# A change to a kernel

A Trainium2 kernel in raw Bass. Each change is traced through the code before it is run; then its result is given, and at the end why.

## The inputs

From the reference program:

~~~python
D_MODEL = 1024
BATCH = 1
SEQ = 512
DEPTH = 2
CHUNK = 128
SGU_GROUPS = 8
SGU_WIDTH = D_MODEL
SGU_GROUP_DIM = SGU_WIDTH // SGU_GROUPS
SB_HEADS = 8
SB_HEAD_DIM = 128
SB_WIDTH = SB_HEADS * SB_HEAD_DIM
Q_BLOCK = 128
D_FF = 4 * D_MODEL
CONV_WIDTH = 3
N_MOD = 6
EPS = 1e-6
IN_COLS = 2 * SGU_WIDTH + 3 * SB_WIDTH + 2 * D_MODEL
kernel_name = "hybrid_sgu_stickbreaking_convffn_trunk"
_drawn_inputs = setup_inputs
def setup_inputs(seed: int = 0) -> dict:
    key = jax.random.key(seed)
    ks = jax.random.split(key, 20)
    L, D = DEPTH, D_MODEL
    nrm = lambda k, shape, sc: jax.random.normal(k, shape, jnp.float32) * sc
    return {
        "x": nrm(ks[0], (BATCH, SEQ, D), 1.0),
        "c": nrm(ks[1], (BATCH, D), 1.0),
        "w_ada": nrm(ks[2], (L, D, N_MOD * D), 0.1 * D ** -0.5),
        "b_ada": nrm(ks[3], (L, N_MOD * D), 0.05),
        "g_pre_mix": 1.0 + nrm(ks[4], (L, D), 0.05),
        "g_post_mix": 1.0 + nrm(ks[5], (L, D), 0.05),
        "g_pre_ffn": 1.0 + nrm(ks[6], (L, D), 0.05),
        "g_post_ffn": 1.0 + nrm(ks[7], (L, D), 0.05),
        "w_in": nrm(ks[8], (L, D, IN_COLS), D ** -0.5),
        "g_sgu": 1.0 + nrm(ks[9], (L, SGU_WIDTH), 0.05),
        "w_spatial": nrm(ks[10], (L, SGU_GROUPS, CHUNK, CHUNK), CHUNK ** -0.5),
        "b_spatial": 1.0 + nrm(ks[11], (L, SGU_GROUPS, CHUNK), 0.1),
        "w_a_out": nrm(ks[12], (L, SGU_WIDTH, D), SGU_WIDTH ** -0.5),
        "w_b_out": nrm(ks[13], (L, SB_WIDTH, D), SB_WIDTH ** -0.5),
        "w_o": nrm(ks[14], (L, D, D), D ** -0.5),
        "w_up": nrm(ks[15], (L, D, 2 * D_FF), D ** -0.5),
        "conv_w": nrm(ks[16], (L, CONV_WIDTH, 2 * D_FF), CONV_WIDTH ** -0.5),
        "conv_b": nrm(ks[17], (L, 2 * D_FF), 0.02),
        "w_down": nrm(ks[18], (L, D_FF, D), D_FF ** -0.5),
    }
def setup_inputs(seed=0):
    import zlib
    import numpy as np
    out = dict(_drawn_inputs(seed))
    spreads = {}
    factors = {}
    for name, (base, spread) in spreads.items():
        noise = np.random.default_rng([zlib.crc32(name.encode()), seed]).standard_normal(out[name].shape)
        drawn = base * np.exp(spread * noise) if base else spread * noise
        out[name] = __import__('jax').numpy.asarray(drawn.astype(out[name].dtype))
    for name, factor in factors.items():
        out[name] = (out[name] * factor).astype(out[name].dtype)
    return out
~~~

## The kernel

This version passes the check below. Parts that the changes do not touch are left out, as marked.

~~~python
from contextlib import ExitStack
import concourse.bass as bass
from concourse import mybir
F32 = mybir.dt.float32
F32R = mybir.dt.float32r
BF16 = mybir.dt.bfloat16
ALU = mybir.AluOpType
ACT = mybir.ActivationFunctionType
P = 128
D = 1024
S = 512
DEPTH = 2
KT = D // P
NC = S // P
HEADS = 8
DFF = 4 * D
QUARTERS = 4
PAIRS = DFF // P
SCALE = float(P) ** -0.5
EPS = 1e-6
HALF = S // 2
U_V = 0
U_U = U_V + KT
U_HEAD = U_U + KT
U_GA = U_HEAD + 4 * HEADS
U_GB = U_GA + KT
U_O = U_GB + 2 * KT
U_FFN = U_O + KT
UPQ = PAIRS // QUARTERS
FQ = 2 * UPQ + KT
UNITS = U_FFN + QUARTERS * FQ
RING = 4
RAW = 2
POSTED = {8: (0, 1, 2), 9: (3, 4, 5), 10: (6, 7)}
DN_ITEMS = (QUARTERS - 1) * KT + 12
def wo_item(k):
    if k < 4:
        return k, slice(0, S)
    return 4 + k % 4, half(0 if k < 8 else 1)
C_BADA = 0
C_GPREM = 48
C_GPOSTM = 56
C_GPREF = 64
C_GPOSTF = 72
C_GSGU = 80
C_CB = 88
C_CW = C_CB + 2 * PAIRS
COLS = C_CW + 3 * 2 * PAIRS
SHIFT_M, SCALE_M, GATE_M, SHIFT_F, SCALE_F, GATE_F = (8 * i for i in range(6))
MODS = 48
ADA_FIRST = 16
ADA_IN = MODS - ADA_FIRST
ADA_USES = ADA_IN + 1 + ADA_FIRST
def half(hf):
    return slice(hf * HALF, (hf + 1) * HALF)
def n_keys(j):
    return S - P * j
def build(nc, xT, cvec, w_stream, w_ada, cols_d, w_sp, b_sp, outT):
    with ExitStack() as ctx:
        def sb(name, shape, dt=F32):
            return ctx.enter_context(nc.sbuf_tensor(name, shape, dt))
        def sem(name):
            return ctx.enter_context(nc.semaphore(name))
        X = sb("X", [P, KT, S])
        HH, HL = sb("HH", [P, KT, S], F32R), sb("HL", [P, KT, S], F32R)
        AH, AL = sb("AH", [P, KT, S], F32R), sb("AL", [P, KT, S], F32R)
        OH, OL = sb("OH", [P, KT, S], F32R), sb("OL", [P, KT, S], F32R)
        M = sb("M", [P, KT, S])
        raw = sb("raw", [P, RAW, D])
        WH, WL = sb("WH", [P, RING, KT, P], F32R), sb("WL", [P, RING, KT, P], F32R)
        SC = sb("SC", [P, 14 * S], F32R)
        T = sb("T", [P, 5, S])
        ada = sb("ada", [P, D])
        cact = sb("cact", [P, D])
        cols = sb("cols", [P, DEPTH * COLS])
        mod = sb("mod", [P, DEPTH * MODS])
        acc = sb("acc", [P, ADA_FIRST])
        coef = sb("coef", [P, 3, KT])
# ... lines 79 to 89 left out
        SPH = {j: SC[:, off[j]:off[j] + n_keys(j)] for j in range(NC)}
        SPL = {j: SC[:, 1280 + off[j]:1280 + off[j] + n_keys(j)] for j in range(NC)}
        ATH = {j: SPH[0] if j == 0 else SC[:, 2560 + off[j] - S:2560 + off[j] - S + n_keys(j)] for j in range(NC)}
        ATL = {j: SPL[0] if j == 0 else SC[:, 3328 + off[j] - S:3328 + off[j] - S + n_keys(j)] for j in range(NC)}
        QH, QL, KH, KL, VH, VL = (SC[:, 4096 + S * i:4096 + S * (i + 1)] for i in range(6))
        WSH, WSL = SC[:, 0:D], SC[:, D:2 * D]
        M_tok = M[:, :, :].rearrange("p m t -> p (m t)").rearrange("p (c d) -> p c d", c=NC)
        ADA0 = [T[:, 0:2].rearrange("p a b -> p (a b)"), T[:, 3:5].rearrange("p a b -> p (a b)"), ada[:, :]]
        Y_BANKS, X_BANKS = (6, 5), (7, 6)
        GA_BANKS = (0, 1, 2, 4)
        GB_BANKS = (5, 6, 7, 3)
        ps = [ctx.enter_context(nc.psum_tensor(f"ps{i}", [P, S], F32)) for i in range(8)]
        w_landed = [sem(f"w_landed{i}") for i in range(RAW)]
        w_hi, w_split, unit_done = sem("w_hi"), sem("w_split"), sem("unit_done")
        half_done = sem("half_done")
        x_landed, cols_landed, c_landed = sem("x_landed"), sem("cols_landed"), sem("c_landed")
        ada_landed, ada_used, ada_first = sem("ada_landed"), sem("ada_used"), sem("ada_first")
        ada0_landed = [sem(f"ada0_landed{i}") for i in range(3)]
        c_ready = sem("c_ready")
        bsp_landed, ws_landed = sem("bsp_landed"), sem("ws_landed")
        pool_consts, dve_consts = sem("pool_consts"), sem("dve_consts")
        ws_split = sem("ws_split")
        xsq, xsum, xroot, x_inv, x_bc = (sem(n) for n in ("xsq", "xsum", "xroot", "x_inv", "x_bc"))
        xnorm, h_hi, h_ready = sem("xnorm"), sem("h_hi"), sem("h_ready")
        y_sq, y_acc, y_sum, y_tail = (sem(n) for n in ("y_sq", "y_acc", "y_sum", "y_tail"))
        y_root, y_inv, y_bc, x_new = (sem(n) for n in ("y_root", "y_inv", "y_bc", "x_new"))
        v_gelu, v_tr, v_copied = sem("v_gelu"), sem("v_tr"), sem("v_copied")
        ln_var, ln_root, vn_ready = sem("ln_var"), sem("ln_root"), sem("vn_ready")
# ... lines 118 to 126 left out
        tap2, conved, gelued, g_ready = sem("tap2"), sem("conved"), sem("gelued"), sem("g_ready")
        dn_added = sem("dn_added")
        out_landed = sem("out_landed")
        act_stage, dve_stage, pe_stage = sem("act_stage"), sem("dve_stage"), sem("pe_stage")
        block = ctx.enter_context(nc.Block())
        def next_layer(l, size, k):
            return nc.s_assert_within(l * size + k + size, size, DEPTH * size - 1,
                                      skip_runtime_bounds_check_because="only where l + 1 is a layer")
        def col(l, c):
            return cols[:, bass.ds(l * COLS + c, 1)]
        @block.sync
        def _(sp):
            sp.dma_start(X[:, :, :], xT).then_inc(x_landed, 16)
            for k in range(ADA_FIRST):
                if k >= 3:
                    sp.wait_ge(ada_first, k - 2)
                sp.dma_start(ADA0[k % 3], w_ada[k]).then_inc(ada0_landed[k % 3], 16)
                if k == 2:
                    for n in range(RAW):
                        sp.dma_start(raw[:, n], w_stream[n]).then_inc(w_landed[n], 16)
                if k == 9:
                    for n in range(RAW, RING):
                        sp.wait_ge(w_split, n - RAW + 1)
                        sp.dma_start(raw[:, n % RAW], w_stream[n]).then_inc(w_landed[n % RAW], 16)
            with sp.Fori(1, DEPTH * UNITS // RAW - 1) as i:
                for s in range(RAW):
                    sp.wait_ge(w_split, i * RAW + (s + 1))
                    sp.dma_start(raw[:, s], w_stream[bass.ds(i * RAW + (s + RAW), 1)].rearrange("o p n -> (o p) n")
                                 ).then_inc(w_landed[s], 16)
            final = DEPTH * 2 * 2 * KT
            sp.wait_ge(x_new, final + KT)
            sp.dma_start(outT[:, :, half(0)], X[:, :, half(0)]).then_inc(out_landed, 16)
            for m in range(0, KT, 2):
                sp.wait_ge(x_new, final + KT + (m + 2))
                sp.dma_start(outT[:, m:m + 2, half(1)], X[:, m:m + 2, half(1)]).then_inc(out_landed, 16)
            sp.wait_ge(out_landed, (1 + KT // 2) * 16)
        @block.gpsimd
        def _(pool):
# ... lines 165 to 168 left out
            nc.gpsimd.affine_select(out=diag[:, 0], in_=ones[:, :], pattern=[[-1, P]], compare_op=ALU.is_ge,
                                    fill=0.0, base=0, channel_multiplier=1).then_inc(pool_consts, 1)
            with pool.Fori(0, DEPTH * UNITS // RING) as i:
                for s in range(RING):
                    pool.wait_ge(w_hi, i * RING + (s + 1))
                    nc.gpsimd.tensor_tensor(WL[:, s].rearrange("p k n -> p (k n)"), raw[:, s % RAW],
                                            WH[:, s].rearrange("p k n -> p (k n)").bitcast(F32),
                                            ALU.subtract).then_inc(w_split, 1)
        @block.scalar
        def _(act):
            def split(l, i, n):
                act.wait_ge(w_landed[n % RAW], (l * (UNITS // RAW) + i * (RING // RAW) + (n // RAW + 1)) * 16)
                act.wait_ge(unit_done, l * UNITS + i * RING + (n + 1))
                nc.scalar.activation(WH[:, n % RING].rearrange("p k n -> p (k n)"), raw[:, n % RAW],
                                     ACT.Copy).then_inc(w_hi, 1)
            def ahead(l, i, base, s):
                split(l, i, base + s + RING)
            def ready(l, i, base, s):
                act.wait_ge(unit_done, l * UNITS + i * 4 + (base + s + 1 + RING))
            def load_ada(l, j):
                act.wait_ge(ada_used, l * ADA_USES + j + 2)
                act.dma_start(ada[:, :], w_ada[bass.ds(l * MODS + (j + ADA_FIRST), 1)].rearrange("o p n -> (o p) n")
                              ).then_inc(ada_landed, 16)
            def square(n, hf, ms):
                for m in ms:
                    act.wait_ge(x_new, (n * 2 + hf) * KT + (m + 1))
                    nc.scalar.activation(M[:, m, half(hf)], X[:, m, half(hf)], ACT.Square).then_inc(xsq, 1)
            def root(bank, hf, which, rooted):
                nc.scalar.activation(roots[:, which], ps[bank][:, hf * HALF:hf * HALF + 2], ACT.Sqrt,
                                     bias=eps[:, 0:1], scale=1.0 / D).then_inc(rooted, 1)
            def t_added(n, k):
                if k < 10:
                    act.wait_ge(y_acc, n * 8 + (k + 1))
                else:
                    act.wait_ge(y_tail, n * 4 + (k - 9))
            def x_root(n, hf):
                act.wait_ge(xsum, n * 2 + (hf + 1))
                root(X_BANKS[hf], hf, 0, xroot)
            def y_root_of(n, hf):
                if hf == 0:
                    act.wait_ge(y_sum, n + 1)
                else:
                    act.wait_ge(y_tail, n * 4 + 4)
                root(Y_BANKS[hf], hf, 1, y_root)
            def shifted(n, hf, between=None):
                for m in range(KT):
                    if m == 2 and between:
                        between()
                    act.wait_ge(xnorm, (n * 2 + hf) * KT + (m + 1))
                    nc.scalar.activation(HH[:, m, half(hf)], M[:, m, half(hf)], ACT.Identity,
                                         bias=coef[:, 2, m:m + 1]).then_inc(h_hi, 1)
            act.sem_inc(wo_evac, 2)
            act.dma_start(cact[:, :], cvec.to_broadcast([P, D])).then_inc(c_landed, 16)
            act.dma_start(cols[:, :], cols_d).then_inc(cols_landed, 16)
            act.wait_ge(c_landed, 16)
            nc.scalar.activation(cact[:, :], cact[:, :], ACT.Silu).then_inc(c_ready, 1)
            act.wait_ge(x_landed, 16)
            act.wait_ge(dve_consts, 1)
            square(0, 0, range(KT))
            x_root(0, 0)
            for n in range(RING):
                split(0, 0, n)
            shifted(0, 0)
            act.sem_inc(act_stage, 1)
            with act.Fori(0, DEPTH) as l:
                square(2 * l, 1, range(KT))
                x_root(2 * l, 1)
                shifted(2 * l, 1)
                act.wait_ge(ada_used, l * ADA_USES + 1)
                act.dma_start(ada[:, :], b_sp[bass.ds(l, 1)].to_broadcast([P, D])).then_inc(bsp_landed, 16)
                act.dma_start(T[:, 3:5], w_sp[bass.ds(l, 1)].rearrange("o p n -> (o p) n").rearrange(
                    "p (a b) -> p a b", a=2)).then_inc(ws_landed, 16)
                with act.Fori(0, KT // 4) as i:
                    for s in range(4):
                        ready(l, i, U_V, s)
                        act.wait_ge(v_tr, l * KT + i * 4 + (s + 1))
# ... lines 245 to 258 left out
                def exps(h, js):
                    for j in js:
                        act.wait_ge(arg_masked, l * 32 + h * 4 + (NC - j))
                        if j < 2:
                            act.wait_ge(attn_ready, l * 32 + h * 4 + (NC - j - 2))
                        nc.scalar.activation(T[:, 3 + j % 2, 0:n_keys(j)], ps[4 + j][:, 0:n_keys(j)],
                                             ACT.Exp).then_inc(attn32, 1)
# ... lines 266 to 333 left out
                def wo_out(k):
                    u, cols_ = wo_item(k)
                    if 4 <= k < 8:
                        act.wait_ge(half_done, l * 8 + (k - 4 + 1))
                    else:
                        ready(l, u // 4, U_O, u % 4)
                    t_added(2 * l, k)
                    nc.scalar.activation(T[:, k % 2, cols_], ps[k % 2][:, cols_], ACT.Square).then_inc(y_sq, 1)
                    nc.scalar.activation(M[:, u, cols_], ps[k % 2][:, cols_], ACT.Copy).then_inc(wo_evac, 1)
# ... lines 343 to 361 left out
                def tap(l, q, i, s):
                    tile = q * UPQ + i * 2 + (s // 2 + PAIRS * (s % 2))
                    act.wait_ge(g_ready, (l * QUARTERS + q) * UPQ + i * 2 + (s // 2 + 1))
                    nc.scalar.activation(T[:, s], ps[s][:, :], ACT.Identity, scale=col(l, tile + (C_CW + 4 * PAIRS)),
                                         bias=col(l, tile + C_CB)).then_inc(tap2, 1)
# ... lines 367 to 387 left out
                def dn_square(k):
                    u, cols_ = wo_item(k)
                    act.wait_ge(dn_added, l * DN_ITEMS + (DN_ITEMS - 12 + k + 1 + 2))
                    t_added(2 * l + 1, k)
                    nc.scalar.activation(T[:, k % 2, cols_], M[:, u, cols_], ACT.Square).then_inc(y_sq, 1)
# ... lines 393 to 404 left out
                with act.If(l < DEPTH - 1):
                    for k in (8, 9):
                        dn_square(k)
                        split(l + 1, 0, k - 8)
                        square(2 * l + 2, 0, POSTED[k])
                    dn_square(10)
                    square(2 * l + 2, 0, POSTED[10])
                    split(l + 1, 0, 2)
                    dn_square(11)
                    x_root(2 * l + 2, 0)
                    y_root_of(2 * l + 1, 1)
                    shifted(2 * l + 2, 0, lambda: split(l + 1, 0, 3))
                with act.Else():
                    for k in range(8, 12):
# ... lines 419 to 421 left out
        def _(dve):
            def ready(l, i, base, s):
                dve.wait_ge(unit_done, l * UNITS + i * 4 + (base + s + 1 + RING))
            def hi_lo(hi, lo, src, done):
                nc.vector.tensor_copy(hi, src)
                dve.drain()
                return nc.vector.tensor_tensor(lo, src, hi.bitcast(F32), ALU.subtract).then_inc(done, 1)
            def ada_unit(l, j):
                dve.wait_ge(ada_landed, l * MODS * 16 + (j + 1) * 16)
                nc.vector.tensor_tensor_reduce(out=ada[:, :], in0=ada[:, :], in1=cact[:, :], scale=1.0, scalar=0.0,
                                               op0=ALU.mult, op1=ALU.add, accum_out=acc[:, 0:1]).then_inc(ada_used, 1)
                dve.drain()
                nc.vector.tensor_tensor(mod[:, bass.ds(l * MODS + j + ADA_FIRST, 1)], acc[:, 0:1],
                                        col(l, j + (C_BADA + ADA_FIRST)), ALU.add)
                dve.drain()
            def modulation(sh, sc, g):
                nc.vector.tensor_copy(coef[:, 2], mod[:, bass.ds(sh, KT)])
                nc.vector.scalar_tensor_tensor(out=coef[:, 0], in0=mod[:, bass.ds(sc, KT)], scalar=1.0,
                                               in1=cols[:, bass.ds(g, KT)], op0=ALU.add, op1=ALU.mult)
                dve.drain()
            def inverse(which, rooted, inverted, count):
                dve.wait_ge(rooted, count)
                nc.vector.reciprocal(roots[:, which], roots[:, which])
                dve.drain()
                for c in range(2):
                    ins = nc.vector.tensor_scalar(diag[:, c], ident[:, :], roots[:, which, c:c + 1], None, ALU.mult)
                ins.then_inc(inverted, 1)
            def x_inverse(n, hf):
                inverse(0, xroot, x_inv, n * 2 + (hf + 1))
            def y_inverse(n, hf):
                inverse(1, y_root, y_inv, n * 2 + (hf + 1))
            def norm(n, hf, between={}):
                t = half(hf)
                def low(m):
                    dve.wait_ge(h_hi, (n * 2 + hf) * KT + (m + 1))
                    nc.vector.scalar_tensor_tensor(out=HL[:, m, t], in0=M[:, m, t],
                                                   scalar=coef[:, 2, m:m + 1],
                                                   in1=HH[:, m, t].bitcast(F32), op0=ALU.add, op1=ALU.subtract
                                                   ).then_inc(h_ready, 1)
                dve.wait_ge(x_bc, n * 2 + (hf + 1))
                for m in range(KT):
                    if m in between:
                        between[m]()
                    nc.vector.scalar_tensor_tensor(out=M[:, m, t], in0=X[:, m, t], scalar=coef[:, 0, m:m + 1],
                                                   in1=ps[X_BANKS[hf]][:, t], op0=ALU.mult, op1=ALU.mult
                                                   ).then_inc(xnorm, 1)
                    if m:
                        low(m - 1)
                low(KT - 1)
                dve.drain()
            def post_coef(l, which):
                gate, g = (GATE_F, C_GPOSTF) if which else (GATE_M, C_GPOSTM)
                nc.vector.scalar_tensor_tensor(out=coef[:, 1], in0=mod[:, bass.ds(l * MODS + gate, KT)], scalar=1.0,
                                               in1=cols[:, bass.ds(l * COLS + g, KT)], op0=ALU.add, op1=ALU.mult)
                dve.drain()
            def add_squares(n, k):
                _, cols_ = wo_item(k)
                dve.wait_ge(y_sq, n * 12 + (k + 1))
                nc.vector.tensor_tensor(T[:, 2, cols_], T[:, 2, cols_], T[:, k % 2, cols_], ALU.add
                                        ).then_inc(y_acc, 1)
                dve.drain()
            def post(n, hf, ms):
                t = half(hf)
                dve.wait_ge(y_bc, n * 2 + (hf + 1))
                for m in ms:
                    nc.vector.scalar_tensor_tensor(out=M[:, m, t], in0=M[:, m, t], scalar=coef[:, 1, m:m + 1],
                                                   in1=ps[Y_BANKS[hf]][:, t], op0=ALU.mult, op1=ALU.mult)
                dve.drain()
                for m in ms:
                    nc.vector.tensor_tensor(X[:, m, t], X[:, m, t], M[:, m, t], ALU.add).then_inc(x_new, 1)
            dve.sem_inc(ada_used, 1)
            dve.sem_inc(v_copied, 2)
            dve.sem_inc(a_ready, 4)
            dve.sem_inc(q_split, 1)
            dve.sem_inc(k_split, 1)
            dve.sem_inc(o_split, 1)
            dve.sem_inc(vb_split, 1)
            dve.sem_inc(ga_used, 4)
            dve.sem_inc(merged, 2)
            dve.sem_inc(conved, 4)
            dve.sem_inc(g_ready, 2)
            dve.sem_inc(dn_added, 2)
            dve.sem_inc(y_acc, 2)
            dve.wait_ge(pool_consts, 2)
            nc.vector.memset(eps[:, :], EPS)
            nc.vector.tensor_scalar(ntri[:, :], diag[:, 0], -1.0, None, ALU.mult)
            nc.vector.tensor_scalar(nones[:, :], ones[:, :], -1.0, None, ALU.mult)
            nc.vector.tensor_scalar(strict[:, :], diag[:, 0], -1.0, 1.0, ALU.mult, ALU.add)
            nc.vector.tensor_scalar(negm[:, :], diag[:, 0], -1e30, None, ALU.mult).then_inc(dve_consts, 1)
            dve.drain()
            dve.sem_inc(x_new, 2 * KT)
            dve.wait_ge(cols_landed, 16)
            dve.wait_ge(c_ready, 1)
            for k in range(ADA_FIRST):
                if k == 4:
                    x_inverse(0, 0)
                dve.wait_ge(ada0_landed[k % 3], 16 * (k // 3 + 1))
                nc.vector.tensor_tensor_reduce(out=ADA0[k % 3], in0=ADA0[k % 3], in1=cact[:, :], scale=1.0,
                                               scalar=0.0, op0=ALU.mult, op1=ALU.add,
                                               accum_out=acc[:, k:k + 1]).then_inc(ada_first, 1)
            dve.drain()
            nc.vector.tensor_tensor(mod[:, 0:ADA_FIRST], acc[:, :], cols[:, C_BADA:C_BADA + ADA_FIRST], ALU.add)
            dve.drain()
            modulation(SHIFT_M, SCALE_M, C_GPREM)
            dve.wait_ge(x_landed, 16)
            norm(0, 0)
            with dve.Fori(0, DEPTH) as l:
                with dve.If(l > 0):
                    for m in range(0, KT, 2):
                        post(2 * l - 1, 1, (m, m + 1))
                x_inverse(2 * l, 1)
                norm(2 * l, 1)
                dve.wait_ge(ws_landed, l * 16 + 16)
                nc.vector.tensor_tensor(diag[:, 0], strict[:, :], ident[:, :], ALU.add)
                dve.drain()
                ws = T[:, 3:5].rearrange("p a b -> p (a b)").rearrange("p (g t) -> p g t", g=KT)
                nc.vector.tensor_tensor(ws, ws, diag[:, 0].unsqueeze(1).to_broadcast([P, KT, P]), ALU.mult)
                dve.drain()
                hi_lo(WSH, WSL, T[:, 3:5].rearrange("p a b -> p (a b)"), ws_split)
                dve.drain()
                with dve.Fori(0, KT // 4) as i:
# ... lines 543 to 558 left out
                for c in range(NC):
                    nc.vector.tensor_scalar(M_tok[:, c], M_tok[:, c], mv[:, c, 0:1], rstd[:, c:c + 1], ALU.subtract,
                                            ALU.mult)
                dve.drain()
                for c in range(NC):
# ... lines 564 to 566 left out
                for c in range(NC):
                    src = M_tok[:, c].rearrange("p (g d) -> p g d", g=KT)
                    nc.vector.tensor_tensor(AL[:, :, c * P:(c + 1) * P], src,
                                            AH[:, :, c * P:(c + 1) * P].bitcast(F32),
                                            ALU.subtract).then_inc(vn_ready, 1)
                dve.wait_ge(bsp_landed, l * 16 + 16)
                dve.sem_inc(dve_stage, 1)
                with dve.Fori(0, KT // 4) as i:
                    for s in range(4):
# ... lines 576 to 581 left out
                        nc.vector.scalar_tensor_tensor(out=fc, in0=fc, scalar=col(l, g + C_GSGU), in1=bias,
                                                       op0=ALU.mult, op1=ALU.add)
                        dve.drain()
                        nc.vector.tensor_tensor(T[:, s], T[:, s], f, ALU.mult)
# ... lines 586 to 589 left out
                def attn(h, js):
                    for j in js:
                        n = n_keys(j)
                        dve.wait_ge(sfx, l * 32 + h * 4 + (NC - j))
                        nc.vector.tensor_tensor(ps[4 + j][:, 0:P], ps[4 + j][:, 0:P], negm[:, :],
                                                ALU.add).then_inc(arg_masked, 1)
                        dve.wait_ge(attn32, l * 32 + h * 4 + (NC - j))
                        hi_lo(ATH[j], ATL[j], T[:, 3 + j % 2, 0:n], attn_ready)
                def out_split(h):
                    dve.wait_ge(av_done, l * HEADS + h + 1)
                    hi_lo(OH[:, bass.ds(h, 1)].rearrange("p o t -> p (o t)"),
                          OL[:, bass.ds(h, 1)].rearrange("p o t -> p (o t)"), ps[3][:, :], o_split)
# ... lines 602 to 633 left out
                with dve.Fori(0, KT // 4) as i:
                    for s in range(4):
                        m = M[:, bass.ds(i * 4 + s, 1)].rearrange("p o t -> p (o t)")
                        dve.wait_ge(ga_sig, l * KT + i * 4 + (s + 1))
                        nc.vector.tensor_tensor(m, m, T[:, s], ALU.mult).then_inc(ga_used, 1)
                dve.drain()
                with dve.Fori(0, KT // 2) as i:
# ... lines 641 to 661 left out
                for ms in POSTED.values():
                    post(2 * l, 0, ms)
                x_inverse(2 * l + 1, 0)
                norm(2 * l + 1, 0, {2: lambda: y_inverse(2 * l, 1)})
                dve.wait_ge(wo_evac, l * 12 + (12 + 2))
                for m in range(0, KT, 2):
                    post(2 * l, 1, (m, m + 1))
                x_inverse(2 * l + 1, 1)
                norm(2 * l + 1, 1)
                def quarter(q, last):
                    with dve.Fori(0, UPQ // 2) as i:
                        for s in range(4):
                            tile = q * UPQ + i * 2 + (s // 2 + PAIRS * (s % 2))
                            dve.wait_ge(tap2, ((l * QUARTERS + q) * UPQ + i * 2) * 2 + (s + 1))
                            nc.vector.scalar_tensor_tensor(out=T[:, s, 1:S], in0=ps[s][:, 0:S - 1],
                                                           scalar=col(l, tile + (C_CW + 2 * PAIRS)), in1=T[:, s, 1:S],
                                                           op0=ALU.mult, op1=ALU.add)
                            dve.drain()
                            nc.vector.scalar_tensor_tensor(out=T[:, s, 2:S], in0=ps[s][:, 0:S - 2],
                                                           scalar=col(l, tile + C_CW), in1=T[:, s, 2:S],
                                                           op0=ALU.mult, op1=ALU.add).then_inc(conved, 1)
                            if s % 2:
                                g = i * 2 + s // 2
                                dve.drain()
                                dve.wait_ge(gelued, (l * QUARTERS + q) * UPQ + g + 1)
                                nc.vector.tensor_tensor(T[:, s], T[:, s - 1], T[:, s], ALU.mult)
                                dve.drain()
                                hi_lo(OH[:, bass.ds(g, 1)].rearrange("p o t -> p (o t)"),
                                      OL[:, bass.ds(g, 1)].rearrange("p o t -> p (o t)"), T[:, s], g_ready)
                            if s == 3:
                                with dve.If(l < DEPTH - 1):
                                    k = q * (UPQ // 2) + i
                                    dve.wait_ge(ada_landed, (l * MODS + k + (ADA_IN + 1)) * 16)
                                    nc.vector.tensor_tensor_reduce(
                                        out=ada[:, :], in0=ada[:, :], in1=cact[:, :], scale=1.0, scalar=0.0,
                                        op0=ALU.mult, op1=ALU.add, accum_out=acc[:, 0:1]).then_inc(ada_used, 1)
                                    dve.drain()
                                    nc.vector.tensor_tensor(mod[:, bass.ds(next_layer(l, MODS, k), 1)], acc[:, 0:1],
                                                            cols[:, bass.ds(next_layer(l, COLS, k + C_BADA), 1)], ALU.add)
                                    dve.drain()
                    dve.drain()
                    if not last:
                        with dve.If(q < 1):
                            nc.vector.memset(M[:, :, :], 0.0)
                        dve.drain()
                        for m in range(KT):
                            n = q * (FQ // 4) + (2 * UPQ // 4 + m // 4)
                            ready(l, n, U_FFN, m % 4)
                            nc.vector.tensor_tensor(M[:, m], M[:, m], ps[4 + m % 2][:, :], ALU.add
                                                    ).then_inc(dn_added, 1)
                        dve.drain()
                def dn_add(k):
                    u, cols_ = wo_item(k)
                    if 4 <= k < 8:
                        dve.wait_ge(half_done, l * 8 + (k + 1))
                    else:
                        ready(l, (QUARTERS - 1) * (FQ // 4) + (2 * UPQ // 4 + u // 4), U_FFN, u % 4)
                    nc.vector.tensor_tensor(M[:, u, cols_], M[:, u, cols_], ps[k % 2][:, cols_], ALU.add
                                            ).then_inc(dn_added, 1)
                with dve.Fori(0, QUARTERS - 1) as q:
                    quarter(q, False)
                quarter(QUARTERS - 1, True)
                nc.vector.memset(T[:, 2], 0.0)
                post_coef(l, 1)
# ... lines 726 to 732 left out
                with dve.If(l < DEPTH - 1):
                    modulation(next_layer(l, MODS, SHIFT_M), next_layer(l, MODS, SCALE_M),
                               next_layer(l, COLS, C_GPREM))
                    dn_add(11)
                    x_inverse(2 * l + 2, 0)
                    norm(2 * l + 2, 0, {2: lambda: y_inverse(2 * l + 1, 1)})
                with dve.Else():
                    dn_add(11)
# ... lines 741 to 744 left out
        def _(pe):
            def mm3(out, wh, wl, xh, xl, start, stop):
                nc.tensor.matmul(out, wh, xh, start=start, stop=False)
                nc.tensor.matmul(out, wh, xl, start=False, stop=False)
                return nc.tensor.matmul(out, wl, xh, start=False, stop=stop)
            def unit(l, i, base, s, bank, src, tiles=None, part=None, between={}, last_part=True):
                t = slice(0, S) if part is None else half(part)
                pe.wait_ge(w_split, l * UNITS + i * 4 + (base + s + 1))
                for k in range(KT):
                    if k in between:
                        between[k]()
                    if tiles:
                        pe.wait_ge(tiles[0], tiles[1] + (k + 1))
                    last = mm3(ps[bank][:, t], WH[:, s, k], WL[:, s, k], src[0][:, k, t], src[1][:, k, t],
                               k == 0, k == KT - 1)
                if last_part:
                    last.then_inc(half_done if part == 0 else unit_done, 1)
            def together(l, i, base, units, banks, src, tiles, part=None, between={}):
                t = slice(0, S) if part is None else half(part)
                for k in range(KT):
                    if k in between:
                        between[k]()
                    pe.wait_ge(tiles[0], tiles[1] + (k + 1))
                    for s in units:
                        if k == 0:
# ... lines 770 to 774 left out
            H, A, O = (HH, HL), (AH, AL), (OH, OL)
            def row_sum(bank, hf, sq, start, stop):
                for c in range(2):
                    last = nc.tensor.matmul(ps[bank][:, hf * HALF + c:hf * HALF + c + 1],
                                            sq[:, hf * HALF + c * P:hf * HALF + (c + 1) * P], ones[:, 0:1],
                                            start=start and c == 0, stop=stop and c == 1, skip_group_check=True)
                return last
            def x_sum(n, hf, ms):
                for m in ms:
                    pe.wait_ge(xsq, (n * 2 + hf) * KT + (m + 1))
                    last = row_sum(X_BANKS[hf], hf, M[:, m], m == 0, m == KT - 1)
                if m == KT - 1:
                    last.then_inc(xsum, 1)
            def y_first(n):
                pe.wait_ge(y_acc, n * 8 + (8 + 2))
                row_sum(Y_BANKS[1], 1, T[:, 2], True, False)
                row_sum(Y_BANKS[0], 0, T[:, 2], True, True).then_inc(y_sum, 1)
            def y_add(n, k):
                pe.wait_ge(y_sq, n * 12 + (k + 1))
                row_sum(Y_BANKS[1], 1, T[:, k % 2], False, k == 11).then_inc(y_tail, 1)
            def broadcast(bank, hf, inverted, done, count):
                pe.wait_ge(inverted, count)
                for c in range(2):
                    last = nc.tensor.matmul(ps[bank][:, hf * HALF + c * P:hf * HALF + (c + 1) * P], ones[:, :],
                                            diag[:, c], start=True, stop=True)
                last.then_inc(done, 1)
            def x_broadcast(n, hf):
                broadcast(X_BANKS[hf], hf, x_inv, x_bc, n * 2 + (hf + 1))
            def y_broadcast(n, hf):
                broadcast(Y_BANKS[hf], hf, y_inv, y_bc, n * 2 + (hf + 1))
# ... lines 805 to 819 left out
            def begin(l, base, n, before):
                together(l, 0, base, range(3), range(4), H, (h_ready, n * 2 * KT), 0,
                         {2: before, 5: lambda: x_sum(n, 1, (0,)), 6: lambda: x_sum(n, 1, (1, 2, 3)),
                          7: lambda: x_sum(n, 1, (4, 5))})
                unit(l, 0, base, 3, 3, H, None, 0, {2: lambda: x_sum(n, 1, (6, 7)), 6: lambda: x_broadcast(n, 1)},
                     last_part=False)
                together(l, 0, base, (0, 1), range(4), H, (h_ready, (n * 2 + 1) * KT), 1)
# ... lines 827 to 833 left out
            with pe.Fori(0, DEPTH) as l:
                def v_transpose(i, s):
                    pe.wait_ge(v_gelu, l * KT + i * 4 + (s + 1))
                    pe.wait_ge(v_copied, l * KT + i * 4 + (s + 1))
                    for c in range(NC):
                        last = nc.tensor.transpose(ps[4 + s % 2][:, c * P:(c + 1) * P], T[:, s, c * P:(c + 1) * P],
                                                   ident[:, :])
                    last.then_inc(v_tr, 1)
                pe.wait_ge(dn_added, l * DN_ITEMS + 2)
                def broadcast_before():
                    with pe.If(l > 0):
                        y_broadcast(2 * l - 1, 1)
# ... lines 846 to 855 left out
                def spatial(g):
                    if g >= 2:
                        pe.wait_ge(a_ready, l * KT + g - 1 + 4)
                    for c in range(NC):
                        last = mm3(ps[4 + g % 2][:, c * P:(c + 1) * P], AH[:, g, c * P:(c + 1) * P],
                                   AL[:, g, c * P:(c + 1) * P], WSH[:, g * P:(g + 1) * P],
                                   WSL[:, g * P:(g + 1) * P], True, True)
                    last.then_inc(f_done, 1)
# ... lines 864 to 873 left out
                def suffix(h, js):
                    for j in js:
                        pe.wait_ge(sp_ready, l * 32 + h * 4 + (NC - j))
                        for k in range(j, NC):
                            at = (k - j) * P
                            for part in (SPH[k], SPL[k]):
                                last = nc.tensor.matmul(ps[4 + j][:, at:n_keys(j)],
                                                        ntri[:, :] if k == j else nones[:, :], part, start=False,
                                                        stop=True, skip_group_check=True)
                        last.then_inc(sfx, 1)
                def values(h):
                    pe.wait_ge(o_split, l * HEADS + h + 1)
                    pe.wait_ge(vb_split, l * HEADS + h + 1 + 1)
                    for j in (3, 2, 1, 0):
                        pe.wait_ge(attn_ready, l * 32 + h * 4 + (NC - j))
                        out = ps[3][:, j * P:S]
                        vh, vl = VH[:, j * P:(j + 1) * P], VL[:, j * P:(j + 1) * P]
                        nc.tensor.matmul(out, vh, ATH[j], start=j == NC - 1, stop=False, skip_group_check=True)
                        nc.tensor.matmul(out, vh, ATL[j], start=False, stop=False, skip_group_check=True)
                        last = nc.tensor.matmul(out, vl, ATH[j], start=False, stop=j == 0, skip_group_check=True)
                    last.then_inc(av_done, 1)
                def scores(h):
                    pe.wait_ge(q_split, l * HEADS + h + 1 + 1)
                    pe.wait_ge(k_split, l * HEADS + h + 1 + 1)
                    for j in (3, 2, 1, 0):
                        mm3(ps[4 + j][:, 0:n_keys(j)], KH[:, j * P:(j + 1) * P], KL[:, j * P:(j + 1) * P],
                            QH[:, j * P:S], QL[:, j * P:S], True, True).then_inc(z_done, 1)
                def head(h, first):
# ... lines 902 to 914 left out
                    if first:
                        pe.wait_ge(a_ready, l * KT + KT + 4)
                    else:
                        values(h - 1)
                    scores(h)
# ... lines 920 to 944 left out
                pe.wait_ge(o_split, l * HEADS + HEADS + 1)
                pe.sem_inc(pe_stage, 1)
                with pe.Fori(0, KT // 2) as i:
                    for s in range(4):
                        pe.wait_ge(merged, l * KT + i * 2 + (s // 2 + 1))
                        unit(l, i, U_GB, s, GB_BANKS[s], O if s % 2 else H)
                def wo_out(k, between):
                    u, _ = wo_item(k)
                    pe.wait_ge(wo_evac, l * 12 + (k + 1))
                    unit(l, u // 4, U_O, u % 4, k % 2, A, None if k else (merged, l * KT + 2),
                         None if k < 4 else k // 8, between)
                last_outputs(2 * l, 0, wo_out, lambda ms: x_sum(2 * l + 1, 0, ms))
                x_broadcast(2 * l + 1, 0)
                def up(q, i, units=range(4), part=None):
                    for s in units:
                        pe.wait_ge(conved, ((l * QUARTERS + q) * UPQ + i * 2) * 2 + (s + 1))
                        unit(l, q * (FQ // 4) + i, U_FFN, s, s, H, None, part)
                def down_two(q, added, banks):
                    pe.wait_ge(dn_added, l * DN_ITEMS + added + 2)
                    together(l, q * (FQ // 4) + 2 * UPQ // 4, U_FFN, (0, 1), banks, O,
                             (g_ready, (l * QUARTERS + q) * UPQ + 2))
                def down(q, k, added, bank, part=None, between={}):
                    u = k if part is None else 4 + k % 4
                    pe.wait_ge(dn_added, l * DN_ITEMS + added + (k + 1))
                    unit(l, q * (FQ // 4) + (2 * UPQ // 4 + u // 4), U_FFN, u % 4, bank, O, None, part, between)
                pe.wait_ge(wo_evac, l * 12 + (12 + 2))
                pe.wait_ge(conved, l * PAIRS * 2 + 4)
                begin(l, U_FFN, 2 * l + 1, lambda: y_broadcast(2 * l, 1))
                up(0, 0, (2, 3), 1)
                pe.sem_inc(pe_stage, 1)
                with pe.Fori(1, UPQ // 2) as i:
                    up(0, i)
                down_two(0, 0, (4, 5))
                for k in range(2, KT):
                    down(0, k, 0, 4 + k % 2)
                with pe.Fori(1, QUARTERS - 1) as q:
                    with pe.Fori(0, UPQ // 2) as i:
                        up(q, i)
                    down_two(q, q * KT, (4, 5))
                    for k in range(2, KT):
                        down(q, k, q * KT, 4 + k % 2)
                with pe.Fori(0, UPQ // 2) as i:
                    up(QUARTERS - 1, i)
                pe.wait_ge(conved, (l + 1) * PAIRS * 2 + (4 - 2))
                down_two(QUARTERS - 1, (QUARTERS - 1) * KT, (0, 1))
                def next_sum(ms):
                    with pe.If(l < DEPTH - 1):
                        x_sum(2 * l + 2, 0, ms)
                last_outputs(2 * l + 1, 2, lambda k, between: down(QUARTERS - 1, k, (QUARTERS - 1) * KT, k % 2,
                                                                   None if k < 4 else k // 8, between), next_sum)
                with pe.If(l < DEPTH - 1):
                    x_broadcast(2 * l + 2, 0)
                with pe.Else():
                    y_broadcast(2 * l + 1, 1)
def kernel(**inputs):
    import numpy as np
# ... lines 1001 to 1003 left out
    L = DEPTH
    def units(w):
        l_, k, n = w.shape
        return w.reshape(l_, k // P, P, n // P, P).transpose(0, 3, 2, 1, 4)
# ... lines 1008 to 1021 left out
    arrays = {
        "xT": a["x"][0].T.reshape(KT, P, S).transpose(1, 0, 2),
        "cvec": a["c"].reshape(1, D),
        "w_stream": stream,
        "w_ada_rows": a["w_ada"].transpose(0, 2, 1).reshape(L * MODS, P, D),
        "cols_d": cols_h.reshape(L * COLS, P).T,
        "w_sp": a["w_spatial"].transpose(0, 3, 1, 2).reshape(L, P, KT * P),
# ... lines 1029 to 1032 left out
    args = [nc.dram_tensor(n, x.shape, mybir.dt.from_np(x.dtype), kind="ExternalInput").ap()
            for n, x in arrays.items()]
    out = nc.dram_tensor("outT", (P, KT, S), F32, kind="ExternalOutput").ap()
# ... lines 1036 to 1040 left out
~~~

## The check

Each version is built for the chip and then run in the instruction-level simulator with its race detector on. The run must end, and the outputs must be finite and agree with the reference within bounds. A version can fail by a data race, a semaphore race, a deadlock, NaN or inf, wrong values, a read of memory that it has not written, or a refusal by the build. The simulator fills memory that was never written with NaN and refuses most reads of bytes that still belong to an earlier tile.

## Change 1, to the kernel above

~~~diff
--- before.py
+++ after.py
@@ -140,11 +140,12 @@
             for k in range(ADA_FIRST):
                 if k >= 3:
                     sp.wait_ge(ada_first, k - 2)
-                sp.dma_start(ADA0[k % 3], w_ada[k]).then_inc(ada0_landed[k % 3], 16)
+                sp.dma_start(ADA0[k % 3], w_ada[k // 2 + (SCALE_M if k % 2 else SHIFT_M)]
+                             ).then_inc(ada0_landed[k % 3], 16)
                 if k == 2:
                     for n in range(RAW):
                         sp.dma_start(raw[:, n], w_stream[n]).then_inc(w_landed[n], 16)
-                if k == 9:
+                if k == 6:
                     for n in range(RAW, RING):
                         sp.wait_ge(w_split, n - RAW + 1)
                         sp.dma_start(raw[:, n % RAW], w_stream[n]).then_inc(w_landed[n % RAW], 16)
@@ -450,24 +451,24 @@
                 inverse(0, xroot, x_inv, n * 2 + (hf + 1))
             def y_inverse(n, hf):
                 inverse(1, y_root, y_inv, n * 2 + (hf + 1))
+            def normed(n, hf, m):
+                nc.vector.scalar_tensor_tensor(out=M[:, m, half(hf)], in0=X[:, m, half(hf)],
+                                               scalar=coef[:, 0, m:m + 1], in1=ps[X_BANKS[hf]][:, half(hf)],
+                                               op0=ALU.mult, op1=ALU.mult).then_inc(xnorm, 1)
+            def norm_low(n, hf, m):
+                dve.wait_ge(h_hi, (n * 2 + hf) * KT + (m + 1))
+                nc.vector.scalar_tensor_tensor(out=HL[:, m, half(hf)], in0=M[:, m, half(hf)],
+                                               scalar=coef[:, 2, m:m + 1], in1=HH[:, m, half(hf)].bitcast(F32),
+                                               op0=ALU.add, op1=ALU.subtract).then_inc(h_ready, 1)
             def norm(n, hf, between={}):
-                t = half(hf)
-                def low(m):
-                    dve.wait_ge(h_hi, (n * 2 + hf) * KT + (m + 1))
-                    nc.vector.scalar_tensor_tensor(out=HL[:, m, t], in0=M[:, m, t],
-                                                   scalar=coef[:, 2, m:m + 1],
-                                                   in1=HH[:, m, t].bitcast(F32), op0=ALU.add, op1=ALU.subtract
-                                                   ).then_inc(h_ready, 1)
                 dve.wait_ge(x_bc, n * 2 + (hf + 1))
                 for m in range(KT):
                     if m in between:
                         between[m]()
-                    nc.vector.scalar_tensor_tensor(out=M[:, m, t], in0=X[:, m, t], scalar=coef[:, 0, m:m + 1],
-                                                   in1=ps[X_BANKS[hf]][:, t], op0=ALU.mult, op1=ALU.mult
-                                                   ).then_inc(xnorm, 1)
+                    normed(n, hf, m)
                     if m:
-                        low(m - 1)
-                low(KT - 1)
+                        norm_low(n, hf, m - 1)
+                norm_low(n, hf, KT - 1)
                 dve.drain()
             def post_coef(l, which):
                 gate, g = (GATE_F, C_GPOSTF) if which else (GATE_M, C_GPOSTM)
@@ -509,22 +510,38 @@
             nc.vector.tensor_scalar(strict[:, :], diag[:, 0], -1.0, 1.0, ALU.mult, ALU.add)
             nc.vector.tensor_scalar(negm[:, :], diag[:, 0], -1e30, None, ALU.mult).then_inc(dve_consts, 1)
             dve.drain()
-            dve.sem_inc(x_new, 2 * KT)
             dve.wait_ge(cols_landed, 16)
             dve.wait_ge(c_ready, 1)
+            tiles = {7: (0, 1), 9: (2, 3), 11: (4, 5), 13: (6,), 15: (7,)}
             for k in range(ADA_FIRST):
-                if k == 4:
-                    x_inverse(0, 0)
                 dve.wait_ge(ada0_landed[k % 3], 16 * (k // 3 + 1))
+                row = k // 2 + (SCALE_M if k % 2 else SHIFT_M)
                 nc.vector.tensor_tensor_reduce(out=ADA0[k % 3], in0=ADA0[k % 3], in1=cact[:, :], scale=1.0,
                                                scalar=0.0, op0=ALU.mult, op1=ALU.add,
-                                               accum_out=acc[:, k:k + 1]).then_inc(ada_first, 1)
+                                               accum_out=acc[:, row:row + 1]).then_inc(ada_first, 1)
+                if k == 6:
+                    x_inverse(0, 0)
+                if k in tiles:
+                    m0, m1 = tiles[k][0], tiles[k][-1] + 1
+                    dve.drain()
+                    for j in (SHIFT_M, SCALE_M):
+                        nc.vector.tensor_tensor(mod[:, j + m0:j + m1], acc[:, j + m0:j + m1],
+                                                cols[:, C_BADA + j + m0:C_BADA + j + m1], ALU.add)
+                    dve.drain()
+                    nc.vector.tensor_copy(coef[:, 2, m0:m1], mod[:, SHIFT_M + m0:SHIFT_M + m1])
+                    nc.vector.scalar_tensor_tensor(out=coef[:, 0, m0:m1], in0=mod[:, SCALE_M + m0:SCALE_M + m1],
+                                                   scalar=1.0, in1=cols[:, C_GPREM + m0:C_GPREM + m1],
+                                                   op0=ALU.add, op1=ALU.mult)
+                    dve.drain()
+                    if k == 7:
+                        dve.wait_ge(x_landed, 16)
+                        dve.wait_ge(x_bc, 1)
+                    for m in tiles[k]:
+                        normed(0, 0, m)
+                        if m:
+                            norm_low(0, 0, m - 1)
+            norm_low(0, 0, KT - 1)
             dve.drain()
-            nc.vector.tensor_tensor(mod[:, 0:ADA_FIRST], acc[:, :], cols[:, C_BADA:C_BADA + ADA_FIRST], ALU.add)
-            dve.drain()
-            modulation(SHIFT_M, SCALE_M, C_GPREM)
-            dve.wait_ge(x_landed, 16)
-            norm(0, 0)
             with dve.Fori(0, DEPTH) as l:
                 with dve.If(l > 0):
                     for m in range(0, KT, 2):
@@ -707,7 +724,7 @@
                         for m in range(KT):
                             n = q * (FQ // 4) + (2 * UPQ // 4 + m // 4)
                             ready(l, n, U_FFN, m % 4)
-                            nc.vector.tensor_tensor(M[:, m], M[:, m], ps[4 + m % 2][:, :], ALU.add
+                            nc.vector.tensor_tensor(M[:, m], M[:, m], ps[4 + m % 4][:, :], ALU.add
                                                     ).then_inc(dn_added, 1)
                         dve.drain()
                 def dn_add(k):
@@ -965,7 +982,7 @@
                              (g_ready, (l * QUARTERS + q) * UPQ + 2))
                 def down(q, k, added, bank, part=None, between={}):
                     u = k if part is None else 4 + k % 4
-                    pe.wait_ge(dn_added, l * DN_ITEMS + added + (k + 1))
+                    pe.wait_ge(dn_added, l * DN_ITEMS + added + (k + 1 if bank < 4 else k - 1))
                     unit(l, q * (FQ // 4) + (2 * UPQ // 4 + u // 4), U_FFN, u % 4, bank, O, None, part, between)
                 pe.wait_ge(wo_evac, l * 12 + (12 + 2))
                 pe.wait_ge(conved, l * PAIRS * 2 + 4)
@@ -976,13 +993,13 @@
                     up(0, i)
                 down_two(0, 0, (4, 5))
                 for k in range(2, KT):
-                    down(0, k, 0, 4 + k % 2)
+                    down(0, k, 0, 4 + k % 4)
                 with pe.Fori(1, QUARTERS - 1) as q:
                     with pe.Fori(0, UPQ // 2) as i:
                         up(q, i)
                     down_two(q, q * KT, (4, 5))
                     for k in range(2, KT):
-                        down(q, k, q * KT, 4 + k % 2)
+                        down(q, k, q * KT, 4 + k % 4)
                 with pe.Fori(0, UPQ // 2) as i:
                     up(QUARTERS - 1, i)
                 pe.wait_ge(conved, (l + 1) * PAIRS * 2 + (4 - 2))
~~~

### Trace

1. The diff, hunk by hunk.
 - Sync queue, load index: `w_ada[k]` becomes `w_ada[k // 2 + (SCALE_M if k % 2 else SHIFT_M)]`. Buffers `ADA0[k % 3]`, semaphores `ada0_landed`, `ada_first`.
 - Sync queue, ring fill: raw tiles 2 and 3 load at `k == 6` rather than 9; `raw`, `w_split`, `w_landed`.
 - Vector `norm`: the body splits into `normed` and `norm_low`; `M`, `X`, `HH`, `HL`, `coef`, `X_BANKS`, `xnorm`, `h_hi`, `h_ready`.
 - Vector prologue: `dve.sem_inc(x_new, 2 * KT)` goes. The reduction writes `acc[:, row]`, `x_inverse(0, 0)` moves to after k = 6, and modulation and norm run in pieces at k = 7, 9, 11, 13, 15.
 - Vector `quarter`: reads `ps[4 + m % 4]`.
 - TensorE `down`: `dn_added` threshold `k - 1` for banks 4 and up; bank `4 + k % 4` in the two loops.

2. Load order. k = 0 gives row 0, k = 1 row 8, k = 6 row 3, k = 7 row 11, k = 15 row 15. All 16 rows appear once, and the vector side computes the same `row`, so `acc` has each column in its place. Slots: the load for k = 3 waits `ada_first` >= 1, for k = 6 waits >= 4, meaning reductions 0 to 3 are finished, and 3 was the last user of slot 0. `ada0_landed[0]` at k = 6 is awaited at 48, the third load of that slot. Consistent.

3. Ring fill at k = 6. After load 6 is issued, the sync queue waits `w_split` >= 1, then >= 2. `w_split` comes from the pool loop, which waits `w_hi`, which comes from `split(0, 0, n)` on the scalar queue. That stands after `square(0, 0, range(KT))` and `x_root(0, 0)`. Could this wait be circular with the vector queue? The chain to `w_split` needs squares, `xsum`, `xroot` and two splits; it needs no ada row after 6. So the new position alone makes no cycle, provided the squares can start.

4. Can the squares start? `square` has `act.wait_ge(x_new, (n * 2 + hf) * KT + (m + 1))`; for n = 0, hf = 0, m = 0 the wait is `x_new` >= 1, and for m = 7 it is >= 8. The increments of `x_new` that are printed are `dve.sem_inc(x_new, 2 * KT)` and `.then_inc(x_new, 1)` in `post`. The first is the removed line. The new prologue goes from `dve.drain()` straight to `dve.wait_ge(cols_landed, 16)`, and none of the added lines increments `x_new`.

5. Might another credit exist in lines left out? Count the passing program: `post` is called on 8 tiles for each of four (n, half) pairs per layer, so 32 a layer and 64 in all. The sync queue ends on `final + KT + (m + 2)` with final = 64 and m = 6, which is 80. 64 + 16 = 80, so the removed credit is exactly the difference. A second credit in an unseen line would exceed the final wait; nothing printed points to one. Other start credits (`y_acc`, `dn_added`, `conved`) sit in the printed vector prologue, and `x_new` is now missing there. Some left-out lines hold `post` calls for 2l+1, but they come inside the layer loop, behind the prologue.

6. Following the queues with `x_new` = 0.
 - Scalar: passes `c_landed`, does Silu, passes `x_landed` and `dve_consts`, then stops at `x_new` >= 1. No `xsq` is raised.
 - TensorE: the first `x_sum` waits `xsq` >= 1, so `xsum` stays 0 (its prologue is partly left out, but the wait is inside `x_sum`).
 - Vector: reductions k = 0 to 6 run, since loads 0 to 6 are issued before the sync wait at k = 6. Then `x_inverse(0, 0)` waits `xroot` >= 1, which the scalar queue raises only after the squares. It stops.
 - Sync: load 6 issued, then `w_split` >= 1 is waited; no `w_hi`, no `w_split`. It stops.
 - Pool: `affine_select` done, then waits `w_hi` >= 1. It stops.
 The first `post` is under `dve.If(l > 0)` or later in layer 0, after `x_inverse(0, 0)`, so no increment of `x_new` can come. All five queues are blocked.

7. Could a race show before that point? Up to k = 6 the vector queue writes separate `acc` columns and the three `ADA0` slots, each covered by `ada0_landed` and `ada_first` as in step 2. ADA0 slots 0 and 1 are T[:,0:2] and T[:,3:5]; scalar work on T is far later. The `raw` loads 0 and 1 touch fresh tiles. `ada_first` waits are monotonic and met by one engine. No earlier fault is apparent.

8. The prologue pieces, were they reached. `tiles` at k = 7 holds (0, 1): rows 0 to 3 and 8 to 11 are already reduced, covering columns 0 and 1 of shift and scale. At k = 13, tile 6 needs row 6 (k = 12) and row 14 (k = 13); at k = 15, tile 7 needs rows 7 and 15 (k = 14, 15). Each piece drains before reading `acc`, `mod` and `coef`. `norm_low(0, 0, m - 1)` for m = 2 at k = 9 uses `coef[:, 2, 1]`, written at k = 7. `norm_low(0, 0, 7)` comes after the loop. The scalar `shifted` reads `coef[:, 2, m]` behind `xnorm`, which the matching `normed` raises after the drain. The order holds.

9. Bank rotation. `down_two` fills banks 4 and 5; k = 2 to 7 take 6, 7, 4, 5, 6, 7, and the vector read `4 + m % 4` matches. `dn_added` starts at 2. For k = 4, bank 4, the wait is added + 3, that is one real add (m = 0, bank 4's reader). For k = 7, bank 7, added + 6 is four adds, m = 0 to 3; m = 3 read bank 7. For k = 2 the threshold is added + 1, already passed by `down_two`'s added + 2, which closes all eight adds of the previous quarter. Banks 6 and 7 hold X and Y rows earlier, but `begin` waits `h_ready` from the second norm half, whose vector reads and the preceding `post` come first. This part closes. (`together` and `last_outputs` are partly left out and are not needed here.)

10. Weighing: the reordered loads, pieced norm and four-bank rotation hold together. The removed `dve.sem_inc(x_new, 2 * KT)` leaves the first square waiting for a count that only later work could raise, on every schedule. The final output wait of 80 would also be out of reach at 64. The forecast is a hang at the start of the run, before any output is written.

Verdict before the run: it deadlocks (chance of passing: 3 in 100).

### Result

The version deadlocked.

~~~text
DeadlockException: Deadlock detected!
simulate(): machine quiescent with 52 timeline(s) still parked — deadlock:
  core 0 I-142: parked on SemWait { wait: SyncWait { sync_type: semaphore, id: 102, ant_name: Some("w_hi"), wait_mode: sem_ge_reg, wait_value: None, wait_reg: Some("Pool_tmp_139") }, receive_overhead_ns: 35 }
  core 0 I-167: parked on SemWait { wait: SyncWait { sync_type: semaphore, id: 136, ant_name: Some("x_new"), wait_mode: sem_ge_imm, wait_value: Some(1), wait_reg: None }, receive_overhead_ns: 8 }
  core 0 I-1931: parked on SemWait { wait: SyncWait { sync_type: semaphore, id: 123, ant_name: Some("xroot"), wait_mode: sem_ge_imm, wait_value: Some(1), wait_reg: None }, receive_overhead_ns: 7 }
[cut]
~~~

## Trying a fix

Steps 4 and 6 found this fault: I-167 is parked on `x_new` at 1, I-1931 on `xroot` at 1, and I-142 on `w_hi`. A repair must restore the 16 start credits; the vector prologue, ahead of its waits, serves the first squares.

~~~diff
--- before.py
+++ after.py
@@ -511,4 +511,5 @@
             nc.vector.tensor_scalar(negm[:, :], diag[:, 0], -1e30, None, ALU.mult).then_inc(dve_consts, 1)
             dve.drain()
+            dve.sem_inc(x_new, 2 * KT)
             dve.wait_ge(cols_landed, 16)
             dve.wait_ge(c_ready, 1)
~~~

The 16 credits let both halves of layer 0 square, so `xsum`, `xroot`, `w_hi` and `w_split` follow, and the last output wait of 80 is met by 64 + 16. The patch brings no new buffer use. The risk is a second fault that the hang hid, in the pieced norm, the earlier ring fill or banks 6 and 7; the printed waits order each of these, while the left-out prologue of the TensorE queue stays unchecked. Chance of passing: 92 in 100.

The patched version passed the check.

The run confirms that the start credits free the stall and that the rest of change 1 agrees with the check; the patched version was not run on a chip. The patch cures the fault, adds no order beyond the kernel before the change, and takes back only the removal of `dve.sem_inc(x_new, 2 * KT)`; the rest of the change stays. "A repair must restore the 16 start credits" is too strong: dropping the `x_new` waits of the first squares of layer 0 (both halves) and lowering the other `x_new` thresholds by 16 would also serve. The pieced norm, earlier ring fill and four banks passed together, so none is proven alone.

## Why change 1 failed

The deciding rule comes from the code: a count waited for must be raised by something that does not depend on that wait. Before the change, `dve.sem_inc(x_new, 2 * KT)` met it for both halves of layer 0, and `act.wait_ge(x_landed, 16)` ordered the data. The Trainium skill's hang-debugging page lists unsatisfiable semaphore waits as a cause of hangs, so a chip would hang too (not run).

The trace in hindsight. The forecast was right. Step 4 decided it, by finding the first wait with its credit removed, and step 6 named the parked waits. Recounted, step 5 holds: 32 `post` increments a layer, 64 in two layers, plus 16 gives the final 80.

Step 5's denial of a second credit rested partly on left-out lines, as did step 6's view of the TensorE prologue. The result settles both as far as the stall goes: `x_new` never reached 1. Steps 8 and 9 cleared the pieced norm and the bank rotation; the patched version keeps both and passes, in the simulator only.

To carry over. When a prologue is rewritten, list every start credit (`sem_inc`) in the removed lines and find which first-trip waits it met; if the remaining increments lie behind those waits, the kernel hangs.
